# A change to a kernel

A Trainium2 kernel in raw Bass. Each change is traced through the code before it is run; then its result is given, and at the end why.

## The inputs

From the reference program:

~~~python
D_MODEL = 1024
BATCH = 1
SEQ = 1024
DEPTH = 1
HEAD_DIM = 64
SWA_Q_HEADS = 8
SWA_KV_HEADS = 2
SWA_WINDOW = 128
DIL_HEADS = 4
DIL_PAIRS = ((128, 1), (512, 4), (2048, 16))
MEM_HEADS = 4
MEM_LEN = 256
BLOCK = 128
ROPE_THETA = 10000.0
LN_EPS = 1e-5
RMS_EPS = 1e-6
DEEPNORM_ALPHA = (2 * DEPTH) ** 0.25
DEEPNORM_BETA = (8 * DEPTH) ** -0.25
W_A = SWA_Q_HEADS * HEAD_DIM
W_KV_A = SWA_KV_HEADS * HEAD_DIM
W_B = DIL_HEADS * HEAD_DIM
W_C = MEM_HEADS * HEAD_DIM
D_MIX = W_A + W_B + W_C
IN_SPLITS = (W_A, W_KV_A, W_KV_A, W_B, W_B, W_B, W_C, D_MIX)
D_IN = sum(IN_SPLITS)
kernel_name = "hymba_swa_sink_dilated_mem_deepnorm"
_drawn_inputs = setup_inputs
def setup_inputs(seed: int = 0) -> dict:
    key = jax.random.key(seed)
    ks = jax.random.split(key, 10)
    x = jax.random.normal(ks[0], (BATCH, SEQ, D_MODEL), jnp.float32)
    mem = jax.random.normal(ks[1], (BATCH, MEM_LEN, D_MODEL), jnp.float32)
    w_in = jax.random.normal(ks[2], (DEPTH, D_MODEL, D_IN), jnp.float32) * D_MODEL ** -0.5
    b_in = 0.02 * jax.random.normal(ks[3], (DEPTH, D_IN), jnp.float32)
    w_mem = jax.random.normal(ks[4], (DEPTH, D_MODEL, 2 * W_C), jnp.float32) * D_MODEL ** -0.5
    attn_sinks = 0.5 * jax.random.normal(ks[5], (DEPTH, SWA_Q_HEADS), jnp.float32)
    g_branch = 1.0 + 0.05 * jax.random.normal(ks[6], (DEPTH, D_MIX), jnp.float32)
    w_out = (jax.random.normal(ks[7], (DEPTH, D_MIX, D_MODEL), jnp.float32)
             * D_MIX ** -0.5 * DEEPNORM_BETA)
    ln_gain = 1.0 + 0.05 * jax.random.normal(ks[8], (DEPTH, D_MODEL), jnp.float32)
    ln_bias = 0.02 * jax.random.normal(ks[9], (DEPTH, D_MODEL), jnp.float32)
    return {"x": x, "mem": mem, "w_in": w_in, "b_in": b_in, "w_mem": w_mem,
            "attn_sinks": attn_sinks, "g_branch": g_branch, "w_out": w_out,
            "ln_gain": ln_gain, "ln_bias": ln_bias}
def setup_inputs(seed=0):
    import zlib
    import numpy as np
    out = dict(_drawn_inputs(seed))
    spreads = {}
    factors = {'attn_sinks': 8.0, 'g_branch': 3.866, 'ln_bias': 2.858}
    for name, (base, spread) in spreads.items():
        noise = np.random.default_rng([zlib.crc32(name.encode()), seed]).standard_normal(out[name].shape)
        drawn = base * np.exp(spread * noise) if base else spread * noise
        out[name] = __import__('jax').numpy.asarray(drawn.astype(out[name].dtype))
    for name, factor in factors.items():
        out[name] = (out[name] * factor).astype(out[name].dtype)
    return out
~~~

## The kernel

This version passes the check below. Parts that the changes do not touch are left out, as marked.

~~~python
from contextlib import ExitStack
import numpy as np
import concourse.bass as bass
from concourse import mybir
F32 = mybir.dt.float32
F32R = mybir.dt.float32r
ALU = mybir.AluOpType
ACT = mybir.ActivationFunctionType
AX = mybir.AxisListType
P = 128
SEQ = 1024
DM = 1024
MEM = 256
NB = SEQ // P
NBM = MEM // P
KT = DM // P
HD = 64
# ... lines 18 to 21 left out
PAIRS = ((128, 1), (512, 4), (2048, 16))
DEPTH = 1
ALPHA = float((2 * DEPTH) ** 0.25)
RMS_EPS = 1e-6
LN_EPS = 1e-5
SCALE = HD ** -0.5
# ... lines 28 to 33 stand in the diff
COL_KB, COL_VB = COL_QB + W_B, COL_QB + 2 * W_B
COL_QC = COL_VB + W_B
COL_Z = COL_QC + W_C
QKV = COL_Z
FT = (W_A + W_B + W_C) // P
def chunks():
    return [("mk", True, 0, None), ("mv", True, W_C, None),
            ("kva", False, COL_KA, None), ("kb", False, COL_KB, None), ("vb", False, COL_VB, None),
            ("q", False, COL_QA, 0), ("q", False, COL_QA + C, C), ("q", False, COL_QB, W_A),
            ("qc", False, COL_QC, W_A + W_B)]
def units():
    out = []
    for i in range(NB):
# ... lines 47 to 49 left out
        c = [("c", i, 2 * j, 2, NBM) for j in range(HC // 2)]
        out += [a[0], b[0], a[1], b[1], a[2], b[2], a[3], b[3], c[0], c[1]]
    return out
UNITS = units()
UB = len(UNITS) // NB
GATE_ITERATIONS = 2
# ... lines 56 to 81 stand in the diff
        return [(0, C * (heads - 1) + nk * P)]
    return [(c, min(c + HALF, nk * P)) for c in range(0, nk * P, HALF)]
def prob_tiles(u):
    kind, i, _, heads, nk = UNITS[u]
    if kind == "b":
        return [(0, t, t * P) for t in range(nk)]
    first = i + 1 - nk if kind == "a" else 0
    return [(hh, first + t, hh * C + t * P) for hh in range(heads) for t in range(nk)]
class Plan:
    def __init__(self):
        self.chunks = chunks()
        self.jobs = [(c, i) for c, (_, of_mem, _, _) in enumerate(self.chunks)
                     for i in range(NBM if of_mem else NB)]
# ... lines 95 to 105 left out
        wide, narrow = [], []
        for what, n in self.steps:
            if what == "rows":
                narrow += [("rows", n, h) for h in range(2)]
            else:
                (narrow if what == "keys" else wide).append((what, n))
        self.pt_unit = []
        self.pt = {}
        narrow.append(("q", 0))
        for v in range(ITERATIONS):
            if 0 <= v - 1 < len(UNITS):
                wide += [("scores", v - 1, c) for c in range(len(key_chunks(v - 1)))]
            if 0 <= v - 2 < len(UNITS):
                for c in range(-(-len(prob_tiles(v - 2)) // 4)):
                    self.pt[v - 2, c] = len(self.pt_unit)
                    self.pt_unit.append(v - 2)
# ... lines 122 to 129 stand in the diff
            assert key[0] != "scores" or wide[n - 3][0] == "job" or wide[n - 3][1] <= key[1] - 2
    def pt_chunks(self, u):
        return [(c, self.pt[u, c]) for c in range(-(-len(prob_tiles(u)) // 4))]
def layer(nc, x, mem, w_in, b_in, w_mem, sinks, g_branch, w_out, ln_gain, ln_bias,
          ident_d, rope_d, mask_a_d, mask_b_d, out):
    plan = Plan()
    jobs, kinds = plan.jobs, plan.chunks
    n_jobs, n_units = len(jobs), len(UNITS)
    with ExitStack() as ctx:
        def sem(name):
            return ctx.enter_context(nc.semaphore(name))
        ident_in, bias_in, rope_in = sem("ident_in"), sem("bias_in"), sem("rope_in")
        gate_cols_in, sinks_in, masks_in = sem("gate_cols_in"), sem("sinks_in"), sem("masks_in")
        wo_in, ln_in = [sem(f"wo_in{k}") for k in range(FT)], sem("ln_in")
        rows_in = [sem(f"rows_in{s}") for s in range(2)]
        chunk_in = [[sem(f"chunk_in{s}{h}") for h in range(2)] for s in range(3)]
        gate_in = [sem(f"gate_in{s}") for s in range(2)]
# ... lines 147 to 153 stand in the diff
        rope_parts, keys_rotated, q_rotated = sem("rope_parts"), sem("keys_rotated"), sem("q_rotated")
        keys_rounded, negated, gate_exp = sem("keys_rounded"), sem("negated"), sem("gate_exp")
        gate_logged, gate_sigmoid, gate_done = sem("gate_logged"), sem("gate_sigmoid"), sem("gate_done")
        q_twice, q_rounded, row_max = sem("q_twice"), sem("q_rounded"), sem("row_max")
        neg_max, sink_gap_ready, sink_exp_ready = sem("neg_max"), sem("sink_gap_ready"), sem("sink_exp_ready")
        probs_ready, pv_done, den_sum = sem("probs_ready"), sem("pv_done"), sem("den_sum")
        den_rcp, o_done = sem("den_rcp"), sem("o_done")
        squares, rms_logged, rms_ready = sem("squares"), sem("rms_logged"), sem("rms_ready")
        o_scaled, y_rounded, y_split = sem("o_scaled"), sem("y_rounded"), sem("y_split")
        wo_rounded, wo_split = sem("wo_rounded"), sem("wo_split")
# ... lines 164 to 169 stand in the diff
        class Region:
            def __init__(self, size):
                nonlocal top
                self.base, top = top, top + size
                self.end = top
        def nbytes(*shape):
            return 4 * int(np.prod(shape))
        r_x = Region(2 * nbytes(KT, SEQ))
        lo_half = r_x.base + nbytes(KT, SEQ)
        x_hi = at("x_hi", [P, KT, SEQ], F32R, r_x.base)
        x_lo = at("x_lo", [P, KT, SEQ], F32R, lo_half)
        wo_hi = at("wo_hi", [P, FT, DM], F32R, r_x.base)
        wo_raw = at("wo_raw", [P, FT, DM], F32, lo_half)
        wo_lo = at("wo_lo", [P, FT, DM], F32R, lo_half)
        r_q = Region(nbytes(NB, DM))
        qo = at("qo", [P, NB, DM], F32, r_q.base)
        y_hi = at("y_hi", [P, NB, FT, P], F32R, r_q.base)
# ... lines 187 to 196 left out
        zt = at("zt", [P, FT, SEQ], F32, r_z.base)
        y_lo = at("y_lo", [P, FT, SEQ], F32R, r_z.base)
# ... lines 199 to 204 left out
        g_hi = [at(f"g_hi{s}", [P, KT, P], F32R, o) for s, o in enumerate(gate)]
        g_raw = [at(f"g_raw{s}", [P, KT, P], F32, o + nbytes(KT, P)) for s, o in enumerate(gate)]
        g_lo = [at(f"g_lo{s}", [P, KT, P], F32R, o + nbytes(KT, P)) for s, o in enumerate(gate)]
        gain = at("gain", [P, DM], F32, r_s.base)
        bias = at("bias", [P, DM], F32, r_s.base + nbytes(DM))
        res = [at(f"res{s}", [P, DM], F32, r_s.base + (2 + s) * nbytes(DM)) for s in range(2)]
# ... lines 211 to 231 left out
        ident = at("ident", [P, P], F32, Region(nbytes(P)).base)
# ... lines 233 to 241 left out
        sq = small("sq", 2, 3)
        rms_log, rms = small("rms_log", 2, 3), small("rms", 2, 3)
        square_out = at("square_out", [P, DM], mybir.dt.bfloat16, e_at[0])
        stats, moments = small("stats", 2, 2, 6), small("moments", 2, 2)
        ln_log, ln_rstd, ln_shift = small("ln_log", 2), small("ln_rstd", 2), small("ln_shift", 2)
        assert top <= nc.sbuf_usable_end, top
        wide = [ctx.enter_context(nc.psum_tensor(f"wide{b}", [P, HALF], F32)) for b in range(3)]
        narrow = [ctx.enter_context(nc.psum_tensor(f"narrow{b}", [P, HALF], F32)) for b in range(2)]
        long_ps = [ctx.enter_context(nc.psum_tensor(f"long_ps{b}", [P, HALF], F32)) for b in range(2)]
        o_ps = ctx.enter_context(nc.psum_tensor("o_ps", [P, HALF], F32))
        def f32(ap):
            return ap.bitcast(F32)
        def bank_of(ring, turns, key):
            n = turns[key]
            return n, ring[n % len(ring)]
# ... lines 257 to 276 left out
        for u, unit in enumerate(UNITS):
# ... lines 278 to 285 left out
        block = ctx.enter_context(nc.Block())
        @block.sync
        def _(sp):
# ... lines 289 to 304 left out
            def load_gate(f):
                if f < 2:
                    sp.wait_ge(wide_full, plan.wide["job", plan.last_job[6]] + 1)
                else:
                    sp.wait_ge(gate_full, 2 * (f - 2) + 2)
# ... lines 310 to 313 left out
            sp.dma_start(ident[:, :], ident_d).then_inc(ident_in, 16)
# ... lines 315 to 320 left out
            sp.dma_start(b_row[:, :], b_in[0, 0:QKV].partition_broadcast(P)).then_inc(bias_in, 16)
            load_rows(4)
            sp.dma_start(rope[:, :, :], rope_d.rearrange("(b p) d -> p b d", p=P)).then_inc(rope_in, 16)
# ... lines 324 to 326 left out
            for r in range(7, NBM + NB):
                load_rows(r)
            with nc.allow_non_contiguous_dma(reason="one value per partition"):
                sp.dma_start(z_bias[:, :], b_in[0, COL_Z:].rearrange("(f p) -> p f", p=P))\
                  .then_inc(gate_cols_in, 16)
                sp.dma_start(g_col[:, :], g_branch[0].rearrange("(f p) -> p f", p=P))\
                  .then_inc(gate_cols_in, 16)
            sp.dma_start(sink_row[:, :], sinks[0].partition_broadcast(P)).then_inc(sinks_in, 16)
            sp.dma_start(mask_a[:, :], mask_a_d).then_inc(masks_in, 16)
            sp.dma_start(mask_b[:, :], mask_b_d).then_inc(masks_in, 16)
            for c in range(4, len(kinds)):
# ... lines 338 to 345 stand in the diff
            def load_residual(i):
                if i >= 2:
                    sp.wait_ge(stored[i % 2], 16 * (i // 2))
                sp.dma_start(res[i % 2][:, :], x[0, i * P:(i + 1) * P, :]).then_inc(res_in[i % 2], 16)
# ... lines 350 to 361 stand in the diff
                pe.wait_ge(rows_in[r % 2], 16 * (r // 2 + 1))
                for h in range(2):
                    n, bank = bank_of(narrow, plan.narrow, ("rows", r, h))
                    if n >= 2:
                        pe.wait_ge(narrow_read[n % 2], n // 2)
                    for j in range(4):
                        k = 4 * h + j
                        t = pe.transpose(bank[:, j * P:(j + 1) * P], rows[r % 2][:, k * P:(k + 1) * P], ident[:, :])
                    t.then_inc(narrow_full, 1)
            def project(n):
# ... lines 372 to 374 left out
                pe.wait_ge(narrow_read[split % 2], split // 2 + 1)
# ... lines 376 to 379 left out
                cols = slice(i * P, (i + 1) * P)
                for h in range(2):
                    pe.wait_ge(chunk_rounded, 2 * c + h + 1)
                    pe.wait_ge(chunk_split, 2 * c + h + 1)
                    for k in range(h * KT // 2, (h + 1) * KT // 2):
                        dst = bank[:, 0:C]
                        pe.matmul(dst, t_hi[:, k, cols], w_hi[s][:, k, :], start=(k == 0), stop=False)
                        pe.matmul(dst, t_hi[:, k, cols], w_lo[s][:, k, :], start=False, stop=False)
                        mm = pe.matmul(dst, t_lo[:, k, cols], w_hi[s][:, k, :], start=False, stop=(k == KT - 1))
                mm.then_inc(wide_full, 1)
            def transpose_keys(k):
# ... lines 391 to 395 left out
                n, bank = bank_of(narrow, plan.narrow, ("keys", k))
                if n >= 2:
                    pe.wait_ge(narrow_read[n % 2], n // 2)
                for h in range(heads):
                    twice = keys2[k % 2][:, h, :, :].rearrange("p a d -> p (a d)")
                    t = pe.transpose(bank[:, h * P:(h + 1) * P], twice, ident[:, :])
                t.then_inc(narrow_full, 1)
# ... lines 403 to 413 stand in the diff
                    if n >= 2:
                        pe.wait_ge(gate_done, n - 1)
                cols = slice(h * HALF, (h + 1) * HALF)
                dst = long_ps[n % 2][:, :]
                for k in range(share * KT // shares, (share + 1) * KT // shares):
                    pe.matmul(dst, g_hi[f % 2][:, k, :], x_hi[:, k, cols], start=(k == 0), stop=False)
                    pe.matmul(dst, g_hi[f % 2][:, k, :], x_lo[:, k, cols], start=False, stop=False)
                    mm = pe.matmul(dst, g_lo[f % 2][:, k, :], x_hi[:, k, cols], start=False, stop=(k == KT - 1))
                if share == shares - 1:
                    mm.then_inc(gate_full, 1)
            def transpose_q(u):
                heads = UNITS[u][3]
                n, bank = bank_of(narrow, plan.narrow, ("q", u))
                if n >= 2:
                    pe.wait_ge(narrow_read[n % 2], n // 2)
# ... lines 429 to 432 left out
                t.then_inc(narrow_full, 1)
            def score(u):
                kind, i, h0, heads, nk = UNITS[u]
                split = plan.narrow["q", u]
                pe.wait_ge(narrow_read[split % 2], split // 2 + 1)
                if u == 0:
                    pe.wait_ge(h_read, n_jobs)
                    last = plan.narrow["keys", len(plan.key_jobs) - 1]
                    pe.wait_ge(narrow_read[last % 2], last // 2 + 1)
                if u >= 2:
                    pe.wait_ge(probs_ready, u - 1)
                for c, (lo, hi) in enumerate(key_chunks(u)):
                    _, bank = bank_of(wide, plan.wide, ("scores", u, c))
                    for hh in range(heads):
                        h = h0 + hh
                        if kind == "a":
                            dst = bank[:, hh * C:hh * C + nk * P]
                            keys = k_a[:, h // (HA // GA), (i + 1 - nk) * P:(i + 1) * P]
                        elif kind == "b":
                            dst, keys = bank[:, 0:hi - lo], k_b[:, h, lo:hi]
                        else:
                            dst, keys = bank[:, hh * C:(hh + 1) * C], k_c[:, h, :]
                        pe.matmul(dst, q_hi[u % QS][:, hh * P:(hh + 1) * P], keys, start=True, stop=False)
                        mm = pe.matmul(dst, q_lo[u % QS][:, hh * P:(hh + 1) * P], keys, start=False, stop=True)
                    mm.then_inc(wide_full, 1)
            def transpose_probs(u):
                pe.wait_ge(probs_ready, u + 1)
                tiles = prob_tiles(u)
                for c, _ in plan.pt_chunks(u):
                    n, bank = bank_of(narrow, plan.narrow, ("probs", u, c))
                    if n >= 2:
                        pe.wait_ge(narrow_read[n % 2], n // 2)
                    for j, (_, _, col) in enumerate(tiles[4 * c:4 * c + 4]):
                        t = pe.transpose(bank[:, j * P:(j + 1) * P], prob[u % 2][:, col:col + P], ident[:, :])
                    t.then_inc(narrow_full, 1)
            def times_v(u):
                heads = UNITS[u][3]
                for c, _ in plan.pt_chunks(u):
                    n = plan.narrow["probs", u, c]
                    pe.wait_ge(narrow_read[n % 2], n // 2 + 1)
                if u >= 1:
                    pe.wait_ge(o_done, u)
                tiles = prob_tiles(u)
                for hh in range(heads):
                    mine = [(n, t) for n, (h, t, _) in enumerate(tiles) if h == hh]
                    for n, t in mine:
                        w = plan.pt[u, n // 4] % 4
                        mm = pe.matmul(o_ps[:, hh * HD:(hh + 1) * HD],
# ... lines 481 to 514 stand in the diff
                    gate_products(v, part)
                for i in range(NB):
                    if OUT_AT[i] <= v < OUT_AT[i] + OUT_ITERATIONS[i]:
                        out_products(i, 2 * (v - OUT_AT[i]) + part, 2 * OUT_ITERATIONS[i])
            filler(0, 0)
            transpose_q(0)
            for v in range(ITERATIONS):
                if 0 <= v - 1 < n_units:
                    score(v - 1)
                if 0 <= v - 2 < n_units:
                    transpose_probs(v - 2)
                if v:
                    filler(v, 0)
                if v + 1 < n_units:
                    transpose_q(v + 1)
# ... lines 530 to 537 stand in the diff
            def chunk_hi(c):
                s = slot_of(c)
                for h in range(2):
                    act.wait_ge(chunk_in[s][h], 16 * (c // 3 + 1))
                    k = slice(h * KT // 2, (h + 1) * KT // 2)
                    act.activation(w_hi[s][:, k, :], w_raw[s][:, k, :], ACT.Copy).then_inc(chunk_rounded, 1)
            def rows_hi(r):
                for h in range(2):
                    act.wait_ge(narrow_full, plan.narrow["rows", r, h] + 1)
                    _, bank = bank_of(narrow, plan.narrow, ("rows", r, h))
                    dst, i = (mem_hi, r) if r < NBM else (x_hi, r - NBM)
                    act.activation(dst[:, 4 * h:4 * h + 4, i * P:(i + 1) * P],
                                   bank[:, :].rearrange("p (k t) -> p k t", k=4), ACT.Copy)\
                       .then_inc(rows_rounded, 1)
            def keys_hi(k):
                dst, heads = key_dst(k)
                act.wait_ge(narrow_full, plan.narrow["keys", k] + 1)
# ... lines 555 to 557 left out
            def gate_hi(f):
                act.wait_ge(gate_in[f % 2], 16 * (f // 2 + 1))
                act.activation(g_hi[f % 2][:, :, :], g_raw[f % 2][:, :, :], ACT.Copy).then_inc(gate_rounded, 1)
# ... lines 561 to 577 left out
            def half_sigmoid(n):
                e = gate_e[n % 2][:, :]
                if n >= 2:
                    act.wait_ge(gate_done, n - 1)
                act.wait_ge(gate_full, n + 1)
                act.activation(e, long_ps[n % 2][:, :], ACT.Exp, bias=neg_z_bias[:, n // 2:n // 2 + 1], scale=-1.0)\
                   .then_inc(gate_exp, 1)
                act.wait_ge(gate_exp, n + 1)
                act.activation(e, e, ACT.Ln, bias=1.0).then_inc(gate_logged, 1)
                act.wait_ge(gate_logged, n + 1)
                act.activation(e, e, ACT.Exp, scale=-1.0).then_inc(gate_sigmoid, 1)
            def unit_q_hi(u):
                heads = UNITS[u][3]
                act.wait_ge(narrow_full, plan.narrow["q", u] + 1)
# ... lines 592 to 596 left out
            def unit_exp(u):
# ... lines 598 to 600 left out
                if kind == "c":
                    _, bank = bank_of(wide, plan.wide, ("scores", u, 0))
                    if u >= 2:
                        act.wait_ge(narrow_full, probs_turn(u - 2) + 1)
                if u >= 4:
                    act.wait_ge(o_done, u - 3)
                for hh in range(heads):
                    cols = slice(hh * C, hh * C + nk * P)
                    src = bank[:, cols] if kind == "c" else prob[s][:, cols]
                    e = act.activation(prob[s][:, cols], src, ACT.Exp, bias=nb[:, r, hh:hh + 1],
                                       accum_out=den[:, r, hh:hh + 1])
                e.then_inc(probs_ready, 1)
                if kind == "a":
                    act.wait_ge(sink_gap_ready, a_index[u] + 1)
                    act.activation(gap_exp[:, r, :], gap[:, r, :], ACT.Exp).then_inc(sink_exp_ready, 1)
            def unit_pt(u):
                for c, w in plan.pt_chunks(u):
                    if w % 2 == 0:
                        act.wait_ge(narrow_full, plan.narrow["probs", u, c] + 1)
                        n, bank = bank_of(narrow, plan.narrow, ("probs", u, c))
                        if w >= 4:
# ... lines 622 to 639 stand in the diff
                if 0 <= v - 2 < n_units:
                    unit_pt(v - 2)
                if 0 <= v - 1 < n_units:
# ... lines 643 to 679 stand in the diff
            def rows_lo(r):
                for h in range(2):
                    dve.wait_ge(rows_rounded, 2 * r + h + 1)
                    n, bank = bank_of(narrow, plan.narrow, ("rows", r, h))
                    hi, lo, i = (mem_hi, mem_lo, r) if r < NBM else (x_hi, x_lo, r - NBM)
                    ks, cols = slice(4 * h, 4 * h + 4), slice(i * P, (i + 1) * P)
                    dve.tensor_tensor(lo[:, ks, cols], bank[:, :].rearrange("p (k t) -> p k t", k=4),
                                      f32(hi[:, ks, cols]), ALU.subtract).then_inc(narrow_read[n % 2], 1)
            def keys_lo(k):
                dst, heads = key_dst(k)
                dve.wait_ge(keys_rounded, k + 1)
                n, bank = bank_of(narrow, plan.narrow, ("keys", k))
                dve.tensor_tensor(dst[HD:P], bank[HD:P, 0:heads * P].rearrange("p (h t) -> p h t", h=heads),
                                  f32(dst[HD:P]), ALU.subtract).then_inc(narrow_read[n % 2], 1)
            rotations = [0]
            def finish_job(n):
# ... lines 696 to 703 left out
                if k is not None and k >= 2:
                    dve.wait_ge(narrow_full, plan.narrow["keys", k - 2] + 1)
# ... lines 706 to 711 left out
                else:
                    b = b_row[:, col:col + C]
                    dst = {"vb": v_b[:, i, :], "qc": qo[:, i, q_col:q_col + C] if q_col is not None else None}\
                        .get(kind, h_sb[:, :])
                    if kind == "kva":
                        dve.tensor_tensor(v_a[:, i, :], bank[:, W_KV:C], b[:, W_KV:C], ALU.add)
                        dst, b = h_sb[:, 0:W_KV], b[:, 0:W_KV]
                    dve.tensor_tensor(dst, bank[:, 0:b.shape[1]], b, ALU.add).then_inc(h_read, 1)
                if kind in ("kva", "kb", "q"):
# ... lines 721 to 730 left out
                    half = HD // 2
# ... lines 732 to 749 left out
            def half_silu(n):
                f, h = divmod(n, 2)
                dve.wait_ge(gate_sigmoid, n + 1)
                dve.scalar_tensor_tensor(zt[:, f, h * HALF:(h + 1) * HALF], long_ps[n % 2][:, :], z_bias[:, f:f + 1],
                                         gate_e[n % 2][:, :], ALU.add, ALU.mult).then_inc(gate_done, 1)
# ... lines 755 to 763 left out
            def unit_max(u):
# ... lines 765 to 776 left out
                for c, (lo, hi) in enumerate(key_chunks(u)):
# ... lines 778 to 784 left out
                    else:
                        for hh in range(heads):
                            cols = slice(hh * C, hh * C + nk * P)
# ... lines 788 to 795 left out
                else:
# ... lines 797 to 800 left out
                    dve.tensor_tensor(gap[:, r, :], nb[:, r, :], ns, ALU.subtract).then_inc(sink_gap_ready, 1)
            def unit_pt(u):
                for c, w in plan.pt_chunks(u):
                    if w % 2 == 1:
                        dve.wait_ge(narrow_full, plan.narrow["probs", u, c] + 1)
# ... lines 806 to 809 left out
                        dve.tensor_copy(prob_t[w % 4][:, 0:size], bank[:, 0:size]).then_inc(narrow_read[n % 2], 1)
            def unit_out(u):
# ... lines 812 to 814 left out
                total = den
                if kind == "a":
# ... lines 817 to 820 left out
                    total = den_all
                dve.reciprocal(rden[:, r, 0:heads], total[:, r, 0:heads]).then_inc(den_rcp, 1)
# ... lines 823 to 825 left out
                dve.tensor_tensor(heads_view(qo[:, i, col:col + heads * HD], heads),
                                  heads_view(o_ps[:, 0:heads * HD], heads),
                                  rden[:, r, 0:heads].unsqueeze(2).to_broadcast([P, heads, HD]), ALU.mult)\
                   .then_inc(o_done, 1)
            dve.wait_ge(negated, 2)
            dve.wait_ge(masks_in, 32)
            unit_q_lo(0)
# ... lines 833 to 840 stand in the diff
                    unit_pt(v - 2)
# ... lines 842 to 888 stand in the diff
                s = slot_of(c)
                for h in range(2):
                    pool.wait_ge(chunk_rounded, 2 * c + h + 1)
                    k = slice(h * KT // 2, (h + 1) * KT // 2)
                    pool.tensor_tensor(w_lo[s][:, k, :], w_raw[s][:, k, :], f32(w_hi[s][:, k, :]), ALU.subtract)\
                        .then_inc(chunk_split, 1)
            def gate_lo(f):
                pool.wait_ge(gate_rounded, f + 1)
                pool.tensor_tensor(g_lo[f % 2][:, :, :], g_raw[f % 2][:, :, :], f32(g_hi[f % 2][:, :, :]),
                                   ALU.subtract).then_inc(gate_split, 1)
            gate_lo(0)
            gate_lo(1)
            def unit_q_twice(u):
                _, i, _, heads, _ = UNITS[u]
                if u >= Q2:
                    pool.wait_ge(narrow_full, plan.narrow["q", u - Q2] + 1)
                q = heads_view(qo[:, i, q_cols(u, 0):q_cols(u, 0) + heads * HD], heads)
                pool.tensor_copy(q2[u % Q2][:, 0:heads, :, :], q.unsqueeze(2).to_broadcast([P, heads, 2, HD]))\
                    .then_inc(q_twice, 1)
            pool.wait_ge(q_rotated, 3 * NB)
            pool.wait_ge(h_read, n_jobs)
            for u in range(Q2 - 1):
                unit_q_twice(u)
            for v in range(ITERATIONS):
                if v + Q2 - 1 < n_units:
                    unit_q_twice(v + Q2 - 1)
# ... lines 915 to 935 stand in the diff
    ang = pos[:, None] * inv[None, :].astype(np.float32)
    c, s = np.cos(ang), np.sin(ang)
    return np.concatenate([c, c, -s, s], axis=1).astype(np.float32)
def masks():
    p = np.arange(P)[:, None]
    d = p + P - np.arange(2 * P)[None, :]
    a = np.where((d >= 0) & (d < WINDOW), 0.0, MASKED).astype(np.float32)
    d = p + (NB - 1) * P - np.arange(SEQ)[None, :]
# ... lines 944 to 961 left out
~~~

## The check

Each version is built for the chip and then run in the instruction-level simulator with its race detector on. The run must end, and the outputs must be finite and agree with the reference within bounds. A version can fail by a data race, a semaphore race, a deadlock, NaN or inf, wrong values, a read of memory that it has not written, or a refusal by the build. The simulator fills memory that was never written with NaN and refuses most reads of bytes that still belong to an earlier tile. The race detector takes semaphore waits and drains, with what follows from them, as order. Queue order serves between TensorE's matmuls and transposes, except in the row-tile case below; on another engine it does not order a compute instruction's write after an earlier compute instruction's read, whatever the distance. It also counts as data races, when nothing orders them, two engines on one PSUM bank and 32-partition quadrant, reads included; two matmuls from different row tiles of one tiling mode into one bank and quadrant; and two Pool instructions in which different Q7 cores both read or both write the same 16 partitions, the cores being counted from each operand's start partition. A wait on an engine's compute instruction covers its earlier compute instructions. Most reads of SBUF or PSUM bytes last written under another tensor's name are refused, padding included.

## Change 1, to the kernel above

~~~diff
--- before.py
+++ after.py
@@ -28,6 +28,7 @@
 MASKED = -1e30
 C = 256
 HALF = 512
+POOL_COLS = 256
 W_A, W_KV, W_B, W_C = HA * HD, GA * HD, HB * HD, HC * HD
 COL_QA, COL_KA, COL_VA = 0, W_A, W_A + W_KV
 COL_QB = COL_VA + W_KV
@@ -56,26 +57,39 @@
 QS = 3
 Q2 = 4
 GATES = 2 * FT
-WO_FIRST = GATE_ITERATIONS * GATES + 2
-WO_TILES = 2
-OUT_ITERATIONS = [6] * (NB - 3) + [9, 6, 1]
-OUT_AT = [WO_FIRST + FT // WO_TILES]
+LAST_TILE_AT = 2 * GATE_ITERATIONS * (FT - 1)
+WO_FIRST = LAST_TILE_AT + 2
+BRANCHES = ((0, W_A), (W_A, W_B), (W_A + W_B, W_C))
+BRANCH_TILES = [list(range(lo // P, (lo + n) // P)) for lo, n in BRANCHES]
+OUT_ITERATIONS = [7] * (NB - 2) + [6, 6]
+OUT_AT = [WO_FIRST + 6]
 for block in range(1, NB):
-    OUT_AT.append(max(OUT_AT[-1] + OUT_ITERATIONS[block - 1], UB * (block + 1) + 9))
-RMS_AT = [v - 5 for v in OUT_AT]
-SCALE_AT = [v - 4 for v in OUT_AT]
-Y_AT = [v - 3 for v in OUT_AT]
-YSPLIT_AT = [v - 2 for v in OUT_AT]
-RES_AT = [[v + -(-n // 2) for v, n in zip(OUT_AT, OUT_ITERATIONS)],
-          [v + n for v, n in zip(OUT_AT, OUT_ITERATIONS)]]
-STATS_AT = RES_AT[1]
-NORM_AT = [v + 1 for v in STATS_AT]
-ITERATIONS = NORM_AT[-1] + 1
-def block_at(v, stage_at):
-    return stage_at.index(v) if v in stage_at else None
-def wo_tiles(v):
-    first = (v - WO_FIRST) * WO_TILES
-    return list(range(first, first + WO_TILES)) if 0 <= first < FT else []
+    OUT_AT.append(max(OUT_AT[-1] + OUT_ITERATIONS[block - 1], UB * (block + 1) + 7 - 4 * (block == NB - 1)))
+def branch_done(i, j):
+    return max(u for u, unit in enumerate(UNITS) if unit[0] == "abc"[j] and unit[1] == i) + 4
+RMS_AT = {(i, j): max(OUT_AT[i] - 6 + j, branch_done(i, j), LAST_TILE_AT + 4) if i < NB - 1 else branch_done(i, j)
+          for i in range(NB) for j in range(3)}
+SCALE_AT = {key: v + 1 for key, v in RMS_AT.items()}
+Y_AT = {key: v + 1 for key, v in SCALE_AT.items()}
+YSPLIT_AT = {key: v + 1 for key, v in Y_AT.items()}
+RES_AT = [{i: OUT_AT[i] + -(-OUT_ITERATIONS[i] // (2 if i < NB - 1 else 1)) for i in range(NB)},
+          {i: OUT_AT[i] + OUT_ITERATIONS[i] for i in range(NB)}]
+STATS_AT = [RES_AT[0], RES_AT[1]]
+NORM_AT = {i: v + 1 for i, v in RES_AT[1].items()}
+ITERATIONS = max(NORM_AT.values()) + 1
+def halves_at(v):
+    n, step = divmod(v, GATE_ITERATIONS)
+    if v < 0 or step < GATE_ITERATIONS - 1 or n >= GATES or n == GATES - 2:
+        return []
+    return [n - 1, n] if n == GATES - 1 else [n]
+def stage_at(v, table):
+    return [key for key, at in sorted(table.items()) if at == v]
+def wo_tile(v):
+    return [v - WO_FIRST] if 0 <= v - WO_FIRST < FT else []
+def out_order(i):
+    halves_of = [[0], [1]] if i < NB - 1 else [[0, 1]]
+    return [(half, k, p) for halves in halves_of for tiles in BRANCH_TILES
+            for half in halves for k in tiles for p in range(3)]
 def key_chunks(u):
     kind, _, _, heads, nk = UNITS[u]
     if kind != "b":
@@ -122,8 +136,7 @@
                     narrow.append(("probs", v - 2, c))
             if v + 1 < len(UNITS):
                 narrow.append(("q", v + 1))
-            if block_at(v, Y_AT) is not None:
-                narrow += [("y", block_at(v, Y_AT), h) for h in range(2)]
+            narrow += [("y", i, j) for i, j in stage_at(v, Y_AT)]
         self.wide = {key: n for n, key in enumerate(wide)}
         self.narrow = {key: n for n, key in enumerate(narrow)}
         for n, key in enumerate(wide):
@@ -147,7 +160,7 @@
         res_in = [sem(f"res_in{s}") for s in range(2)]
         stored = [sem(f"stored{s}") for s in range(2)]
         wide_full, narrow_full = sem("wide_full"), sem("narrow_full")
-        gate_full, out_full = sem("gate_full"), sem("out_full")
+        gate_full, x_used, out_full = sem("gate_full"), sem("x_used"), sem("out_full")
         narrow_read = [sem(f"narrow_read{b}") for b in range(2)]
         rows_rounded, chunk_rounded, chunk_split = sem("rows_rounded"), sem("chunk_rounded"), sem("chunk_split")
         gate_rounded, gate_split, h_read = sem("gate_rounded"), sem("gate_split"), sem("h_read")
@@ -164,6 +177,7 @@
         res_sum, ln_part, ln_stats = sem("res_sum"), sem("ln_part"), sem("ln_stats")
         ln_logged, ln_rstd_ready, ln_shift_ready = sem("ln_logged"), sem("ln_rstd_ready"), sem("ln_shift_ready")
         normed, gained, finished = sem("normed"), sem("gained"), sem("finished")
+        centred, finished_dve = sem("centred"), sem("finished_dve")
         top = -(-nc.sbuf_base // 32) * 32
         def at(name, shape, dt, offset):
             return nc.alloc_sbuf_tensor_at(name, shape, dt, offset=offset)
@@ -338,8 +352,11 @@
                 load_chunk(c)
             for f in range(FT):
                 load_gate(f)
-            sp.wait_ge(gate_full, GATES)
             for k in range(FT):
+                if k < FT - 1:
+                    sp.wait_ge(x_used, k + 1)
+                else:
+                    sp.wait_ge(gate_full, GATES)
                 sp.dma_start(wo_raw[:, k, :], w_out[0, k * P:(k + 1) * P, :]).then_inc(wo_in[k], 16)
             sp.dma_start(gain[:, :], ln_gain[0].partition_broadcast(P)).then_inc(ln_in, 16)
             sp.dma_start(bias[:, :], ln_bias[0].partition_broadcast(P)).then_inc(ln_in, 16)
@@ -350,12 +367,20 @@
             load_residual(0)
             load_residual(1)
             for i in range(NB):
+                if i == NB - 1:
+                    sp.wait_ge(finished_dve, 1)
+                    sp.dma_start(out[0, i * P:(i + 1) * P, POOL_COLS:], res[i % 2][:, POOL_COLS:])\
+                      .then_inc(stored[i % 2], 16)
+                    sp.wait_ge(finished, i + 1)
+                    sp.dma_start(out[0, i * P:(i + 1) * P, 0:POOL_COLS], res[i % 2][:, 0:POOL_COLS])\
+                      .then_inc(stored[i % 2], 16)
+                    continue
                 sp.wait_ge(finished, i + 1)
                 sp.dma_start(out[0, i * P:(i + 1) * P, :], res[i % 2][:, :]).then_inc(stored[i % 2], 16)
                 if i + 2 < NB:
                     load_residual(i + 2)
-            for s in range(2):
-                sp.wait_ge(stored[s], 16 * (NB // 2))
+            sp.wait_ge(stored[0], 16 * (NB // 2))
+            sp.wait_ge(stored[1], 16 * (NB // 2 + 1))
         @block.tensor
         def _(pe):
             def transpose_rows(r):
@@ -403,11 +428,31 @@
             pe.wait_ge(ident_in, 16)
             for what, n in plan.steps:
                 {"rows": transpose_rows, "job": project, "keys": transpose_keys}[what](n)
+            def last_gate_products(k):
+                f = FT - 1
+                if k == 0:
+                    pe.wait_ge(gate_rounded, f + 1)
+                    pe.wait_ge(gate_split, f + 1)
+                for h in range(2):
+                    if k == 0:
+                        pe.wait_ge(gate_done, 2 * f + h - 1)
+                    cols = slice(h * HALF, (h + 1) * HALF)
+                    dst = long_ps[h][:, :]
+                    pe.matmul(dst, g_hi[f % 2][:, k, :], x_hi[:, k, cols], start=(k == 0), stop=False)
+                    pe.matmul(dst, g_hi[f % 2][:, k, :], x_lo[:, k, cols], start=False, stop=False)
+                    mm = pe.matmul(dst, g_lo[f % 2][:, k, :], x_hi[:, k, cols], start=False, stop=(k == KT - 1))
+                    if k == KT - 1:
+                        mm.then_inc(gate_full, 1)
+                if k < KT - 1:
+                    mm.then_inc(x_used, 1)
             def gate_products(v, part):
                 n, step = divmod(v, GATE_ITERATIONS)
                 f, h = divmod(n, 2)
                 shares = 2 * GATE_ITERATIONS
                 share = 2 * step + part
+                if f == FT - 1:
+                    last_gate_products(shares * h + share)
+                    return
                 if share == 0:
                     pe.wait_ge(gate_rounded, f + 1)
                     pe.wait_ge(gate_split, f + 1)
@@ -481,34 +526,32 @@
                                        prob_t[w][:, (n % 4) * P:(n % 4 + 1) * P], v_tile(u, t, hh),
                                        start=(n == mine[0][0]), stop=(n == mine[-1][0]))
                 mm.then_inc(pv_done, 1)
-            def transpose_y(i):
-                pe.wait_ge(o_scaled, i + 1)
-                for h in range(2):
-                    n, bank = bank_of(narrow, plan.narrow, ("y", i, h))
-                    if n >= 2:
-                        pe.wait_ge(narrow_read[n % 2], n // 2)
-                    for j in range(4):
-                        f = 4 * h + j
-                        t = pe.transpose(bank[:, j * P:(j + 1) * P], qo[:, i, f * P:(f + 1) * P], ident[:, :])
-                    t.then_inc(narrow_full, 1)
+            def transpose_y(i, j):
+                pe.wait_ge(o_scaled, 3 * i + j + 1)
+                n, bank = bank_of(narrow, plan.narrow, ("y", i, j))
+                pe.wait_ge(narrow_read[n % 2], n // 2)
+                for c, f in enumerate(BRANCH_TILES[j]):
+                    t = pe.transpose(bank[:, c * P:(c + 1) * P], qo[:, i, f * P:(f + 1) * P], ident[:, :])
+                t.then_inc(narrow_full, 1)
             def out_products(i, share, shares):
-                passes = [(y_hi[:, i, k, :], wo_hi, k) for k in range(FT)] + \
-                         [(y_hi[:, i, k, :], wo_lo, k) for k in range(FT)] + \
-                         [(y_lo[:, k, i * P:(i + 1) * P], wo_hi, k) for k in range(FT)]
-                total = 2 * len(passes)
-                for n in range(share * total // shares, (share + 1) * total // shares):
-                    half, p = divmod(n, len(passes))
-                    if n == 0:
-                        pe.wait_ge(y_split, i + 1)
-                        pe.wait_ge(wo_split, FT)
-                    if p == 0 and i == 0:
+                order = out_order(i)
+                half_done = {half: max(n for n, o in enumerate(order) if o[0] == half) for half in range(2)}
+                for n in range(share * len(order) // shares, (share + 1) * len(order) // shares):
+                    half, k, p = order[n]
+                    j = max(b for b in range(3) if BRANCH_TILES[b][0] <= k)
+                    if p == 0 and k == BRANCH_TILES[j][0]:
+                        pe.wait_ge(y_split, 3 * i + j + 1)
+                    if p == 0 and i == 0 and half == 0:
+                        pe.wait_ge(wo_split, k + 1)
+                    if p == 0 and k == 0 and i == 0:
                         pe.wait_ge(gate_done, GATES - 1 + half)
-                    if p == 0 and i > 0:
+                    if p == 0 and k == 0 and i > 0:
                         pe.wait_ge(res_sum, 2 * i + half - 1)
-                    y, w, k = passes[p]
+                    y = y_lo[:, k, i * P:(i + 1) * P] if p == 2 else y_hi[:, i, k, :]
+                    w = wo_lo if p == 1 else wo_hi
                     mm = pe.matmul(long_ps[half][:, :], y, w[:, k, half * HALF:(half + 1) * HALF],
-                                   start=(p == 0), stop=(p == len(passes) - 1))
-                    if p == len(passes) - 1:
+                                   start=(k == 0 and p == 0), stop=(n == half_done[half]))
+                    if n == half_done[half]:
                         mm.then_inc(out_full, 1)
             def filler(v, part):
                 if v < GATE_ITERATIONS * GATES:
@@ -530,8 +573,8 @@
                 filler(v, 1)
                 if 0 <= v - 3 < n_units:
                     times_v(v - 3)
-                if block_at(v, Y_AT) is not None:
-                    transpose_y(block_at(v, Y_AT))
+                for i, j in stage_at(v, Y_AT):
+                    transpose_y(i, j)
         @block.scalar
         def _(act):
             nc.scalar.preload_act_table_set("natural_log_exp_and_others")
@@ -622,18 +665,19 @@
                             act.wait_ge(pv_done, plan.pt_unit[w - 4] + 1)
                         size = P * len(prob_tiles(u)[4 * c:4 * c + 4])
                         act.activation(prob_t[w % 4][:, 0:size], bank[:, 0:size], ACT.Copy).then_inc(narrow_read[n % 2], 1)
-            def block_rms(i):
-                act.wait_ge(o_done, UB * (i + 1))
-                if i == 0:
+            def branch_rms(i, j):
+                lo, n = BRANCHES[j]
+                act.wait_ge(o_done, branch_done(i, j) - 3)
+                if i == 0 and j == 0:
                     act.wait_ge(gate_done, GATES)
-                for j, (lo, n) in enumerate(((0, W_A), (W_A, W_B), (W_A + W_B, W_C))):
-                    sqr = act.activation(square_out[:, lo:lo + n], qo[:, i, lo:lo + n], ACT.Square, scale=float(n) ** -0.5,
-                                         accum_out=sq[:, i % 2, j:j + 1])
-                sqr.then_inc(squares, 1)
-                act.wait_ge(squares, i + 1)
-                act.activation(rms_log[:, i % 2, :], sq[:, i % 2, :], ACT.Ln, bias=RMS_EPS).then_inc(rms_logged, 1)
-                act.wait_ge(rms_logged, i + 1)
-                act.activation(rms[:, i % 2, :], rms_log[:, i % 2, :], ACT.Exp, scale=-0.5).then_inc(rms_ready, 1)
+                act.activation(square_out[:, lo:lo + n], qo[:, i, lo:lo + n], ACT.Square, scale=float(n) ** -0.5,
+                               accum_out=sq[:, i % 2, j:j + 1]).then_inc(squares, 1)
+                act.wait_ge(squares, 3 * i + j + 1)
+                act.activation(rms_log[:, i % 2, j:j + 1], sq[:, i % 2, j:j + 1], ACT.Ln, bias=RMS_EPS)\
+                   .then_inc(rms_logged, 1)
+                act.wait_ge(rms_logged, 3 * i + j + 1)
+                act.activation(rms[:, i % 2, j:j + 1], rms_log[:, i % 2, j:j + 1], ACT.Exp, scale=-0.5)\
+                   .then_inc(rms_ready, 1)
             act.wait_ge(negated, 2)
             unit_q_hi(0)
             for v in range(ITERATIONS):
@@ -643,37 +687,34 @@
                     unit_exp(v - 1)
                 if v + 1 < n_units:
                     unit_q_hi(v + 1)
-                if v % GATE_ITERATIONS == GATE_ITERATIONS - 1 and v < GATE_ITERATIONS * GATES:
-                    half_sigmoid(v // GATE_ITERATIONS)
+                for n in halves_at(v):
+                    half_sigmoid(n)
                 f, since = divmod(v, 2 * GATE_ITERATIONS)
                 if since == GATE_ITERATIONS and 1 <= f < FT - 1:
                     gate_hi(f + 1)
-                for k in wo_tiles(v):
-                    act.wait_ge(gate_cols_in, 32)
+                for k in wo_tile(v):
                     act.wait_ge(wo_in[k], 16)
                     act.activation(wo_hi[:, k, :], wo_raw[:, k, :], ACT.Copy, scale=g_col[:, k:k + 1])\
                        .then_inc(wo_rounded, 1)
-                i = block_at(v, RMS_AT)
-                if i is not None:
-                    block_rms(i)
-                i = block_at(v, YSPLIT_AT)
-                if i is not None:
-                    n = plan.narrow["y", i, 1]
+                for i, j in stage_at(v, RMS_AT):
+                    branch_rms(i, j)
+                for i, j in stage_at(v, YSPLIT_AT):
+                    n = plan.narrow["y", i, j]
                     act.wait_ge(narrow_read[n % 2], n // 2 + 1)
-                    act.activation(y_hi[:, i, :, :], zt[:, :, i * P:(i + 1) * P], ACT.Copy).then_inc(y_rounded, 1)
-                i = block_at(v, STATS_AT)
-                if i is not None:
+                    f = slice(BRANCH_TILES[j][0], BRANCH_TILES[j][-1] + 1)
+                    act.activation(y_hi[:, i, f, :], zt[:, f, i * P:(i + 1) * P], ACT.Copy).then_inc(y_rounded, 1)
+                for i in stage_at(v, STATS_AT[1]):
                     s = i % 2
                     act.wait_ge(ln_stats, i + 1)
                     act.activation(ln_log[:, s:s + 1], moments[:, s, 1:2], ACT.Ln, bias=LN_EPS).then_inc(ln_logged, 1)
                     act.wait_ge(ln_logged, i + 1)
                     act.activation(ln_rstd[:, s:s + 1], ln_log[:, s:s + 1], ACT.Exp, scale=-0.5)\
                        .then_inc(ln_rstd_ready, 1)
-                i = block_at(v, NORM_AT)
-                if i is not None:
+                for i in stage_at(v, NORM_AT):
                     s = i % 2
+                    cols = slice(0, DM if i < NB - 1 else POOL_COLS)
                     act.wait_ge(ln_shift_ready, i + 1)
-                    act.activation(res[s][:, :], res[s][:, :], ACT.Identity, bias=ln_shift[:, s:s + 1],
+                    act.activation(res[s][:, cols], res[s][:, cols], ACT.Identity, bias=ln_shift[:, s:s + 1],
                                    scale=ln_rstd[:, s:s + 1]).then_inc(normed, 1)
         @block.vector
         def _(dve):
@@ -833,8 +874,8 @@
             for v in range(ITERATIONS):
                 if 0 <= v - 4 < n_units:
                     unit_out(v - 4)
-                if v % GATE_ITERATIONS == 0 and 0 < v <= GATE_ITERATIONS * GATES:
-                    half_silu(v // GATE_ITERATIONS - 1)
+                for n in halves_at(v - 1):
+                    half_silu(n)
                 if 0 <= v - 1 < n_units:
                     unit_max(v - 1)
                 if 0 <= v - 2 < n_units:
@@ -842,47 +883,49 @@
                 if v + 1 < n_units:
                     unit_q_lo(v + 1)
                 for half in range(2):
-                    i = block_at(v, RES_AT[half])
-                    if i is not None:
+                    for i in stage_at(v, RES_AT[half]):
                         cols = slice(half * HALF, (half + 1) * HALF)
                         dve.wait_ge(res_in[i % 2], 16 * (i // 2 + 1))
                         dve.wait_ge(out_full, 2 * i + half + 1)
                         dve.scalar_tensor_tensor(res[i % 2][:, cols], res[i % 2][:, cols], ALPHA, long_ps[half][:, :],
                                                  ALU.mult, ALU.add).then_inc(res_sum, 1)
-                for k in wo_tiles(v):
+                for k in wo_tile(v):
                     dve.wait_ge(wo_rounded, k + 1)
                     dve.scalar_tensor_tensor(wo_lo[:, k, :], wo_raw[:, k, :], g_col[:, k:k + 1], f32(wo_hi[:, k, :]),
                                              ALU.mult, ALU.subtract).then_inc(wo_split, 1)
-                i = block_at(v, SCALE_AT)
-                if i is not None:
-                    dve.wait_ge(rms_ready, i + 1)
-                    for j, (lo, n) in enumerate(((0, W_A), (W_A, W_B), (W_A + W_B, W_C))):
-                        ts = dve.tensor_scalar(qo[:, i, lo:lo + n], qo[:, i, lo:lo + n], rms[:, i % 2, j:j + 1], None,
-                                               ALU.mult)
-                    ts.then_inc(o_scaled, 1)
-                i = block_at(v, Y_AT)
-                if i is not None:
-                    for h in range(2):
-                        dve.wait_ge(narrow_full, plan.narrow["y", i, h] + 1)
-                        n, bank = bank_of(narrow, plan.narrow, ("y", i, h))
-                        z = zt[:, 4 * h:4 * h + 4, i * P:(i + 1) * P]
-                        dve.tensor_tensor(z, bank[:, :].rearrange("p (f t) -> p f t", f=4), z, ALU.mult)\
-                           .then_inc(narrow_read[n % 2], 1)
-                i = block_at(v, STATS_AT)
-                if i is not None:
-                    s = i % 2
-                    dve.wait_ge(res_sum, 2 * i + 2)
-                    for h in range(2):
-                        bs = dve.bn_stats(stats[:, s, h, :], res[s][:, h * HALF:(h + 1) * HALF])
-                    bs.then_inc(ln_part, 1)
-                    dve.wait_ge(ln_part, i + 1)
-                    dve.bn_aggr(moments[:, s, :], stats[:, s, :, :]).then_inc(ln_stats, 1)
-                i = block_at(v, NORM_AT)
-                if i is not None:
+                for i, j in stage_at(v, SCALE_AT):
+                    lo, n = BRANCHES[j]
+                    dve.wait_ge(rms_ready, 3 * i + j + 1)
+                    dve.tensor_scalar(qo[:, i, lo:lo + n], qo[:, i, lo:lo + n], rms[:, i % 2, j:j + 1], None,
+                                      ALU.mult).then_inc(o_scaled, 1)
+                for i, j in stage_at(v, Y_AT):
+                    n, bank = bank_of(narrow, plan.narrow, ("y", i, j))
+                    dve.wait_ge(narrow_full, n + 1)
+                    tiles = len(BRANCH_TILES[j])
+                    z = zt[:, BRANCH_TILES[j][0]:BRANCH_TILES[j][-1] + 1, i * P:(i + 1) * P]
+                    dve.tensor_tensor(z, bank[:, 0:tiles * P].rearrange("p (f t) -> p f t", f=tiles), z, ALU.mult)\
+                       .then_inc(narrow_read[n % 2], 1)
+                for half in range(2):
+                    for i in stage_at(v, STATS_AT[half]):
+                        dve.wait_ge(res_sum, 2 * i + half + 1)
+                        dve.bn_stats(stats[:, i % 2, half, :], res[i % 2][:, half * HALF:(half + 1) * HALF])\
+                           .then_inc(ln_part, 1)
+                for i in stage_at(v, STATS_AT[1]):
+                    dve.wait_ge(ln_part, 2 * i + 2)
+                    dve.bn_aggr(moments[:, i % 2, :], stats[:, i % 2, :, :]).then_inc(ln_stats, 1)
+                for i in stage_at(v, NORM_AT):
                     s = i % 2
                     dve.wait_ge(ln_rstd_ready, i + 1)
                     dve.scalar_tensor_tensor(ln_shift[:, s:s + 1], moments[:, s, 0:1], -1.0, ln_rstd[:, s:s + 1],
                                              ALU.mult, ALU.mult).then_inc(ln_shift_ready, 1)
+                    if i == NB - 1:
+                        cols = slice(POOL_COLS, DM)
+                        dve.wait_ge(ln_in, 32)
+                        dve.scalar_tensor_tensor(res[s][:, cols], res[s][:, cols], moments[:, s, 0:1], gain[:, cols],
+                                                 ALU.subtract, ALU.mult).then_inc(centred, 1)
+                        dve.wait_ge(centred, 1)
+                        dve.scalar_tensor_tensor(res[s][:, cols], res[s][:, cols], ln_rstd[:, s:s + 1], bias[:, cols],
+                                                 ALU.mult, ALU.add).then_inc(finished_dve, 1)
         @block.gpsimd
         def _(pool):
             for c in range(len(kinds)):
@@ -915,21 +958,20 @@
                 f, since = divmod(v, 2 * GATE_ITERATIONS)
                 if since == GATE_ITERATIONS and 1 <= f < FT - 1:
                     gate_lo(f + 1)
-                i = block_at(v, YSPLIT_AT)
-                if i is not None:
-                    pool.wait_ge(y_rounded, i + 1)
-                    cols = slice(i * P, (i + 1) * P)
-                    pool.tensor_tensor(y_lo[:, :, cols], zt[:, :, cols], f32(y_hi[:, i, :, :]), ALU.subtract)\
+                for i, j in stage_at(v, YSPLIT_AT):
+                    pool.wait_ge(y_rounded, 3 * i + j + 1)
+                    f, cols = slice(BRANCH_TILES[j][0], BRANCH_TILES[j][-1] + 1), slice(i * P, (i + 1) * P)
+                    pool.tensor_tensor(y_lo[:, f, cols], zt[:, f, cols], f32(y_hi[:, i, f, :]), ALU.subtract)\
                         .then_inc(y_split, 1)
-                i = block_at(v, NORM_AT)
-                if i is not None:
+                for i in stage_at(v, NORM_AT):
                     s = i % 2
+                    cols = slice(0, DM if i < NB - 1 else POOL_COLS)
                     if i == 0:
                         pool.wait_ge(ln_in, 32)
                     pool.wait_ge(normed, i + 1)
-                    pool.tensor_tensor(res[s][:, :], res[s][:, :], gain[:, :], ALU.mult).then_inc(gained, 1)
+                    pool.tensor_tensor(res[s][:, cols], res[s][:, cols], gain[:, cols], ALU.mult).then_inc(gained, 1)
                     pool.wait_ge(gained, i + 1)
-                    pool.tensor_tensor(res[s][:, :], res[s][:, :], bias[:, :], ALU.add).then_inc(finished, 1)
+                    pool.tensor_tensor(res[s][:, cols], res[s][:, cols], bias[:, cols], ALU.add).then_inc(finished, 1)
 def rope_table():
     pos = np.arange(SEQ, dtype=np.float32)
     inv = np.float32(10000.0) ** (-np.arange(0, HD, 2, dtype=np.float32) / np.float32(HD))
~~~

### Trace

1. The hunks, in order.
   - Constants: POOL_COLS=256. LAST_TILE_AT=28, WO_FIRST=30, new OUT_ITERATIONS, OUT_AT, RMS/SCALE/Y/YSPLIT tables keyed (i,j), RES/STATS/NORM tables, and helpers.
   - Plan: one narrow turn per (i,j) instead of two per block.
   - Semaphores: `x_used`, `centred`, `finished_dve` are added.
   - Sync: `wo_raw` loads per k on `x_used`. Block 7 is stored in two pieces, with `stored[1]` at NB//2+1.
   - PE: `last_gate_products` (both `long_ps` banks), `transpose_y(i,j)`, and a reordered `out_products`.
   - ACT: `branch_rms`, two sigmoids at v=31, per-branch `y_hi`. The `gate_cols_in` wait goes.
   - DVE: per-branch scale and y, per-half `bn_stats`, and the last block's columns 256..1023.
   - Pool: per-branch `y_lo`, fewer columns in block 7.

2. Tables. OUT_AT = 36, 43, 50, 57, 64, 71, 78, then max(84, 87-4)=84. `branch_done(i,j)` is 10i+10, 10i+11, 10i+13. RMS_AT: i=0 gives 32,32,32; i=1 gives 37,38,39; i=6 gives 72,73,74; i=7 gives 80,81,83. These times never decrease in (i,j) order, so every `3 * i + j + 1` count matches its increment. YSPLIT is RMS+3: 35 for block 0 (OUT_AT 36), 77 for (6,2) (OUT_AT 78). ITERATIONS = 92.

3. Last gate tile. v=28..31 with two parts give k=0..7. Could `long_ps` be overwritten too early? At k=0, `pe.wait_ge(gate_done, 2 * f + h - 1)` is 13 and 14, the silus of halves 12 and 13, the last readers of banks 0 and 1. Could PE hang at v=28 on 14? `half_silu(13)` is in DVE's v=28, straight after `unit_out(24)`, and needs only ACT's v=27 and PE's v=27 work. No cycle. The two open groups lie in different banks, so one `start` does not clear the other's bits; the Trainium skill's PSUM page limits the clearing to the bank written.

4. Sigmoids. `halves_at(29)` is [], `halves_at(31)` is [14,15]. Half 14 waits gate_done 13 and gate_full 15; half 15 waits 14 and 16. DVE runs both silus at v=32, via `halves_at(v - 1)`; at v=0 the v<0 guard returns []. Every half occurs once.

5. Early `wo_raw`. It lies at `lo_half`, so `wo_raw[:, k, :]` covers `x_lo[:, k, :]` exactly (SEQ=DM=1024). Does anything still read x_lo[k]? `x_used` is raised on the third product of h=1, which covers that tile's other reads and all earlier matmuls. k=7 waits gate_full 16. ACT's `wo_hi[:, k, :]` over `x_hi[:, k, :]` follows `wo_in[k]`, hence the same products. The gain and bias loads still come after gate_full 16 on this queue.

6. Removed `gate_cols_in` wait. Who orders ACT's read of `g_col`? ACT waits `negated` 2, and `neg_z_bias` derives from `z_bias`, loaded on the same semaphore as `g_col`. The lines that negate are left out. A correct wait on two DMAs in flight on one semaphore must be for 32, because the Trainium skill's DMA page says a smaller count can be filled by either transfer. DVE's printed reads of `z_bias` and `g_col` likewise carry no wait of their own. This leaves a small residue of doubt, not a finding.

7. RMS hazards. `o_done >= branch_done - 3` is u+1 for the branch's last unit, and `unit_out(u)` heads DVE's iteration u+4. `square_out` over `e_at[0]` follows gate_done 16, and later rewrites follow the `squares` waits. `rms[:, i % 2, j]` is rewritten for i+2: did DVE read it already? ACT's YSPLIT of block i waited narrow_read, which follows DVE's scale through `o_scaled` and the transpose. This also covers `rms_log`.

8. y turns. Block 0 puts three transposes at v=34 into two narrow banks. The third waits `narrow_read[n % 2]` for the first's read, and DVE reads them in turn without needing the third. Plan order (probs, q, y) equals PE order. Sizes are 512, 256, 256 columns, within a bank. DVE's `zt` read after its silu write is ordered: gate_done 16, ACT, `rms_ready`, `o_scaled`, `narrow_full`. `y_hi[:, i, f, :]` overlays only that branch's `qo` columns, already transposed, so block 7's running b and c units are untouched. Pool's `y_lo` over `zt` follows `y_rounded`.

9. Output products. There are 48 per block. i<7: half 0 ends at n=23, half 1 at 47. i=7: the order is branch, half, k; half 0 ends at n=41, half 1 at 47, which is what `half_done` computes. `start` is k=0, p=0, so each bank gets one start. For block 0, half 0 waits `wo_split` k+1; tile 7 is made at v=37 and needed at n=21, about v=39. Half 1 comes later on PE. `y_split` is waited at each branch start. Block 7's half 1 starts at n=12 in v=85 and waits res_sum 14, produced at v=84. Blocks 0..5: half 0 is finished at OUT_AT+3 and read at +4, with PE then in the other bank. No conflict.

10. LayerNorm. `ln_part` now counts 2 per block and the wait is 2i+2. Is rewriting `stats` ordered after `bn_aggr` two blocks back? DVE's NORM waited `ln_rstd_ready`, which follows `ln_stats`. `moments` and `ln_shift` are protected through `res_in`, whose load waits `stored` of block i-2.

11. Last block, v=91. ACT and Pool take columns 0..255, DVE 256..1023: disjoint. DVE's in-place write follows its own `bn_stats` reads through `ln_stats` and `ln_rstd_ready`. `ln_in` 32 covers gain and bias. `(res - mean) * gain`, then `* rstd + bias`, equals the normalisation; `centred` orders the two passes. All SBUF inputs start at partition 0, so no quadrant issue arises. Stores wait `finished_dve` 1 and `finished` 8. stored[1] receives blocks 1, 3, 5 plus two pieces, 5*16=80, equal to `16 * (NB // 2 + 1)`.

12. Cross-engine cycles at the tail. v=82: DVE waits PE's transpose of y(7,0); PE first does block 6 products, needing res_sum 12 (v=78). v=86: PE needs only branch 0; branch 2's `y_split` (v=86) is needed at n=36, v=88. RES of block 7 at v=90 waits out_full 16 from v=89. No cycle appears.

13. Weighing. Nothing found breaks order, counts or values. The riskiest access is the early DMA into `wo_raw` over live x tiles, closed by `sp.wait_ge(x_used, k + 1)` on the last product of that k. One dependence on unprinted code is the `g_col` order of step 6. The forecast is a pass.

Verdict before the run: it passes the check (chance of passing: 89 in 100).

### Result

The version passed the check.

## Why change 1 passed

A near version deadlocked:

~~~text
DeadlockException: Deadlock detected!
simulate(): machine quiescent with 17 timeline(s) still parked — deadlock:
  core 0 I-226: parked on SemWait { wait: SyncWait { sync_type: semaphore, id: 178, ant_name: Some("finished"), wait_mode: sem_ge_imm, wait_value: Some(1), wait_reg: None }, receive_overhead_ns: 0 }
  core 0 I-3343: parked on SemWait { wait: SyncWait { sync_type: semaphore, id: 167, ant_name: Some("y_split"), wait_mode: sem_ge_imm, wait_value: Some(1), wait_reg: None }, receive_overhead_ns: 12 }
[cut]
~~~

From that version to this one:

~~~diff
--- before.py
+++ after.py
@@ -63,5 +63,5 @@
 BRANCH_TILES = [list(range(lo // P, (lo + n) // P)) for lo, n in BRANCHES]
 OUT_ITERATIONS = [7] * (NB - 2) + [6, 6]
-OUT_AT = [WO_FIRST + 5]
+OUT_AT = [WO_FIRST + 6]
 for block in range(1, NB):
     OUT_AT.append(max(OUT_AT[-1] + OUT_ITERATIONS[block - 1], UB * (block + 1) + 7 - 4 * (block == NB - 1)))
~~~

The tightest place is the distance between splitting y and multiplying by it. With `OUT_AT = [WO_FIRST + 6]`, block 0's products start at iteration 36, while all three of its branches are squared at 32 and split at 35.

In the near version the products start at 35. The floor `LAST_TILE_AT + 4` still holds RMS at 32, so the split stays at 35 as well. PE's `filler(35, 0)` then waits `pe.wait_ge(y_split, 3 * i + j + 1)`, value 1, before `transpose_q(36)`. ACT in iteration 35 calls `unit_q_hi(36)` before the YSPLIT stage, and that call waits for the turn `("q", 36)` on `narrow_full`. Pool raises `y_split` only after ACT's `y_rounded`. PE waits for Pool, Pool for ACT, and ACT for a later PE instruction.

The message prints I-3343 parked on `y_split` at 1, and I-226 on `finished` at 1, the first store, which is downstream. The ACT and Pool waits are cut from the message, so those two links are read from the printed code, where the order of the calls fixes them.

With the products at 36, the latest PE instruction that the split waits for is `transpose_q(36)`, which PE issues in iteration 35 with no wait on `y_split` before it. The deciding rule comes from the code: each engine runs its stream in order, so a product issued before `transpose_q` must start in a later iteration than its split.

On a chip. No chip run of this version is shown, and a pass in the simulator leaves that open.

The trace in hindsight. The forecast was right. Step 2 came nearest to the deciding fact: "35 for block 0 (OUT_AT 36)". It recorded the one-iteration margin without saying why it is needed. The order of `filler`, `transpose_q` and `unit_q_hi` within an iteration was not followed. Step 12 looked for cycles only at the tail, and step 13 ranked the early `wo_raw` load as riskiest, so the real risk was only partly closed.

Step 6 rested on left-out lines for the order of `g_col`; the pass settles that doubt for the simulator's detector only.

To carry over. When stages of a software pipeline are moved by iteration tables, check each consumer that sits before another instruction its producer's engine awaits in the same iteration. Here a product placed before `transpose_q` must start at least one iteration after the split placed behind `unit_q_hi`.
